# A change to a kernel

A Trainium2 kernel in Tile. Each change is traced through the code before it is run; then its result is given, and at the end why.

## The inputs

From the reference program:

~~~python
D_MODEL = 1024
BATCH = 1
SEQ = 512
DEPTH = 1
CHUNK = 64
EPS = 1e-6
A_HEADS = 8
A_DK = 128
A_DV = 256
CONV_W = 4
B_HEADS = 4
B_DK = 256
B_DV = 512
ROPE_BASE = 10000.0
D_FF = 4 * D_MODEL
A_QK = A_HEADS * A_DK
A_V = A_HEADS * A_DV
B_QK = B_HEADS * B_DK
B_V = B_HEADS * B_DV
IN_SIZES = (A_QK, A_QK, A_V, A_V, A_HEADS, A_HEADS, B_QK, B_QK, B_V, B_V, D_MODEL, D_MODEL)
D_IN = sum(IN_SIZES)
kernel_name = "hybrid_gdn_retention_sandwich_block"
_drawn_inputs = setup_inputs
def setup_inputs(seed: int = 0) -> dict:
    key = jax.random.key(seed)
    ks = jax.random.split(key, 16)
    L = DEPTH
    def nrm(k, shape, fan_in):
        return jax.random.normal(k, shape, jnp.float32) * fan_in ** -0.5
    def gain(k, shape):
        return 1.0 + 0.05 * jax.random.normal(k, shape, jnp.float32)
    x = jax.random.normal(ks[0], (BATCH, SEQ, D_MODEL), jnp.float32)
    dt = jnp.exp(jax.random.uniform(ks[8], (L, A_HEADS), jnp.float32,
                                    minval=math.log(1e-3), maxval=math.log(1e-1)))
    dt_bias = dt + jnp.log(-jnp.expm1(-dt))
    a_log = jnp.log(jax.random.uniform(ks[9], (L, A_HEADS), jnp.float32, minval=1.0, maxval=16.0))
    return {
        "x": x,
        "norm_mix_pre": gain(ks[1], (L, D_MODEL)),
        "norm_mix_post": gain(ks[2], (L, D_MODEL)),
        "norm_mlp_pre": gain(ks[3], (L, D_MODEL)),
        "norm_mlp_post": gain(ks[4], (L, D_MODEL)),
        "w_in": nrm(ks[5], (L, D_MODEL, D_IN), D_MODEL),
        "conv_a": nrm(ks[6], (L, CONV_W, 2 * A_QK + A_V), CONV_W),
        "a_log": a_log,
        "dt_bias": dt_bias,
        "norm_a": gain(ks[7], (L, A_DV)),
        "norm_b": gain(ks[10], (L, B_V)),
        "w_br_a": nrm(ks[11], (L, A_V, D_MODEL), A_V),
        "w_br_b": nrm(ks[12], (L, B_V, D_MODEL), B_V),
        "w_out": nrm(ks[13], (L, D_MODEL, D_MODEL), D_MODEL),
        "w_up": nrm(ks[14], (L, D_MODEL, D_FF), D_MODEL),
        "w_down": nrm(ks[15], (L, D_FF, D_MODEL), D_FF),
    }
def setup_inputs(seed=0):
    import zlib
    import numpy as np
    out = dict(_drawn_inputs(seed))
    spreads = {}
    factors = {}
    for name, (base, spread) in spreads.items():
        noise = np.random.default_rng([zlib.crc32(name.encode()), seed]).standard_normal(out[name].shape)
        drawn = base * np.exp(spread * noise) if base else spread * noise
        out[name] = __import__('jax').numpy.asarray(drawn.astype(out[name].dtype))
    for name, factor in factors.items():
        out[name] = (out[name] * factor).astype(out[name].dtype)
    return out
~~~

## The kernel

This version passes the check below. Parts that the changes do not touch are left out, as marked.

~~~python
import itertools
from contextlib import ExitStack
import numpy as np
import concourse.bass as bass
import concourse.tile as tile
from concourse import mybir
from concourse._compat import with_exitstack
F32 = mybir.dt.float32
F32R = mybir.dt.float32r
I32 = mybir.dt.int32
BF16 = mybir.dt.bfloat16
AF = mybir.ActivationFunctionType
ALU = mybir.AluOpType
PSUM = bass.MemoryType.PSUM
DRAM = bass.MemoryType.DRAM
P = 128
T = 512
D = 1024
EPS = 1e-6
OFF_QA, OFF_KA, OFF_VA, OFF_ZA = 0, 1024, 2048, 4096
OFF_BA = 6144
OFF_QB, OFF_KB, OFF_VB, OFF_GB = 6160, 7184, 8208, 10256
OFF_GA, OFF_GBR = 12304, 13328
DFF = 4096
# ... lines 25 to 35 left out
    same = (s // 64) == (t // 64)
# ... lines 37 to 49 left out
def hybrid_block_kernel(ctx: ExitStack, tc: tile.TileContext, a: dict, out: bass.AP):
# ... lines 51 to 55 left out
    cp = ctx.enter_context(tc.tile_pool(name="cp", bufs=1))
    ring = ctx.enter_context(tc.tile_pool(name="ring", bufs=3))
# ... lines 58 to 61 left out
    act = ctx.enter_context(tc.tile_pool(name="act", bufs=2))
    sm = ctx.enter_context(tc.tile_pool(name="sm", bufs=2))
    seen, passed = (sm.tile([1, 80], F32, tag=f"mark{i}", name="mark", bufs=1) for i in range(2))
    psm = ctx.enter_context(tc.tile_pool(name="psm", bufs=4, space=PSUM))
    psx = ctx.enter_context(tc.tile_pool(name="psx", bufs=4, space=PSUM))
    dr = ctx.enter_context(tc.tile_pool(name="dr", bufs=2, space=DRAM))
    def mm3(ps, lhs, rhs, first, last):
        lh, ll = lhs
        rh, rl = rhs
        nc.tensor.matmul(ps, lh, rh, start=first, stop=False)
        nc.tensor.matmul(ps, lh, rl, start=False, stop=False)
        nc.tensor.matmul(ps, ll, rh, start=False, stop=last)
    def weights(src, k0, nk, c0, ncols, keep=None, paced=True):
# ... lines 75 to 77 left out
        raw = pool.tile([P, 1024], F32, tag=tag, name="raw", bufs=2)
# ... lines 79 to 81 left out
        )
        copies, adds = trickle.pop(0) if paced and i >= 13 and trickle else ([], [])
        with tc.issue_after(load.ins):
            for copy in copies:
                copy()
        wts = split_weights(raw, n, nk, keep, 200 if i >= 6 else 0)
        for pair in adds:
            k = next(marks)
# ... lines 90 to 94 left out
    def accumulate(dst, src):
        tc.keep_in_program_order(nc.gpsimd.dma_start(dst, src, accum_op=ALU.add))
    def split_weights(raw, n, nk, keep=None, ahead=200):
        if keep is None:
            hi = ring.tile([P, 1024], F32R, tag="whi", name="whi")
            lo = ring.tile([P, 1024], F32R, tag="wlo", name="wlo")
        else:
            hi, lo = keep
        with tc.high_priority(ahead):
# ... lines 104 to 109 left out
    class BlockSums:
        def __init__(self, src, c1, c2, tag, krow0=0):
            def block(kh, c):
                rows = slice((krow0 + 4 * kh) * P, (krow0 + 4 * kh + 4) * P)
                return src[rows, c : c + 512].rearrange("(k p) c -> p k c", p=P)
            self.w12, self.first = block(0, c2), [block(0, c1), block(0, c1), block(1, c2), block(1, c1)]
            self.t = [dr.tile([P, 4, 512], F32, tag=f"{tag}{i}", name="sums", bufs=1) for i in range(4)]
        def copies(self):
            def copy(i, k):
                nc.sync.dma_start(self.t[i][:, k : k + 2, :], self.first[i][:, k : k + 2, :])
            return [lambda i=i, k=k: copy(i, k) for i in (2, 1, 3, 0) for k in (0, 2)]
        def adds(self):
            for i, k in itertools.product((2, 0, 1, 3), (0, 2)):
                src = (self.w12, self.t[2], self.w12, self.t[1])[i]
                yield self.t[i][:, k : k + 2, :], src[:, k : k + 2, :]
        def weights(self, i, ks, keep=None):
            return block_weights(self.t[i - 1][:, 2 * ks : 2 * ks + 2, :], keep)
    def block_weights(block, keep=None):
        n = next(loads)
        pool, tag = raw_pools[n % len(raw_pools)]
        raw = pool.tile([P, 1024], F32, tag=tag, name="raw", bufs=2)
        nc.sync.dma_start(raw.rearrange("p (k c) -> p k c", k=2), block)
        return split_weights(raw, 1024, 2, keep)
    def seven(src, c1, c2, sums, product, temp, out, krow0=0):
        def bank(pool):
            if pool is psx:
                return [psx.tile([P, T], F32, tag="dl", name="dl", bufs=3) for _ in range(2)]
            return [psm.tile([P, T], F32, tag="mm", name="mm") for _ in range(2)]
        def plain(pss, x, kh, c, first):
            for ks in range(2):
                product(pss, x, ks, weights(src, krow0 + 4 * kh + 2 * ks, 2, c, 512, paced=False), first)
        def summed(pss, x, i, first):
            for ks in range(2):
                product(pss, x, ks, sums.weights(i, ks), first)
# ... lines 144 to 168 left out
    def seven_rows(src, c1, c2, sums, product, temp, acc, done, keeps, krow0):
        def bank(pool, tag, bufs):
            return [pool.tile([P, T], F32, tag=tag, name=tag, bufs=bufs) for _ in range(2)]
        def plain(pss, x, kh, c, first):
            for ks in range(2):
                product(pss, x, ks, weights(src, krow0 + 4 * kh + 2 * ks, 2, c, 512, paced=False), first)
        def summed(pss, x, i, first):
            for ks in range(2):
                product(pss, x, ks, sums.weights(i, ks), first)
        def row_by_row(pss, x, i, first, then):
            wts = [sums.weights(i, ks, next(keeps)) for ks in range(2)]
            for t in range(2):
                for ks in range(2):
                    product(pss, x, ks, wts[ks], first, [t])
                then(t)
        def add(th, ch, u, op, rows=range(2)):
            for t in rows:
                dst = acc(2 * th + t, ch)
                nc.vector.tensor_tensor(dst, dst, u[t], op)
# ... lines 188 to 212 left out
        def right(t):
            with tc.high_priority(400):
                add(1, 1, d, ALU.subtract, [t])
        def left(t):
            with tc.high_priority(100):
                add(1, 0, d, ALU.add, [t])
            done(2 + t, (1, 0))
# ... lines 220 to 240 left out
    def feature_major(src, xs, c0, ncols, kts, krow0=0, paced=True):
        nf = ncols // P
        pss = [psm.tile([P, xs[0].shape[2]], F32, tag="mm", name="mm") for _ in range(nf)]
        step = 1024 // ncols
        for k0 in range(0, kts, step):
            wh, wl = weights(src, krow0 + k0, step, c0, ncols, paced=paced)
            for f in range(nf):
                fs = slice(f * P, (f + 1) * P)
                for kk in range(step):
                    kt = k0 + kk
                    mm3(
                        pss[f],
                        (wh[:, kk, fs], wl[:, kk, fs]),
                        (xs[0][:, kt, :], xs[1][:, kt, :]),
                        kt == 0,
                        kt == kts - 1,
                    )
        return pss
    def token_major(src, lhs, c0, kts, krow0=0):
        pss = [psm.tile([P, T], F32, tag="mm", name="mm") for _ in range(4)]
# ... lines 261 to 274 left out
    def x_tile(kt):
        return [x[:, kt, :] for x in xs]
    def rsqrt(xv, n, name):
        yi = sm.tile([P, n], I32, tag=f"rs_i{n}", name="rs_i")
        y = sm.tile([P, n], F32, tag=f"rs_{name}", name="rs_y")
        t = sm.tile([P, n], F32, tag=f"rs_t{n}", name="rs_t")
        nc.vector.tensor_scalar(yi, xv.bitcast(I32), 1, None, ALU.logical_shift_right)
        nc.vector.tensor_scalar(y.bitcast(I32), yi, -1, 1597463007, ALU.mult, ALU.add)
        for _ in range(3):
            nc.vector.scalar_tensor_tensor(t, y, -0.5, y, ALU.mult, ALU.mult)
            nc.vector.tensor_tensor(t, t, xv, ALU.mult)
            nc.vector.scalar_tensor_tensor(y, t, 1.5, y, ALU.add, ALU.mult)
        return y
    def split_from(ps, hi, lo, scale):
        done = nc.scalar.activation(hi, ps, AF.Copy, scale=scale)
        nc.vector.scalar_tensor_tensor(lo, ps, scale, hi, ALU.mult, ALU.subtract)
        return done
    cmat = cp.tile([P, 3 * P], F32, name="cmat")
    ident, tri = cmat[:, 0:P], cmat[:, P : 2 * P]
    ab = cp.tile([P, 16], F32, name="ab")
    ones = cp.tile([P, P], F32, name="ones")
    nc.vector.memset(ones, 1.0)
    later = cp.tile([P, P], F32R, name="later")
    vecs = cp.tile([P, 18], F32, name="vecs")
    convw = cp.tile([P, P], F32, name="convw")
    na, nb = vecs[:, 0:2], vecs[:, 2:18]
    def transpose(ps, src):
        nc.tensor.transpose(ps, src, ident)
    xs = [act.tile([P, 8, T], F32R, tag="actT", name="actT") for _ in range(2)]
    acc = cp.tile([P, 8, T], F32, name="acc")
    eg = cp.tile([P, 4, 8], F32, name="eg")
    neg_eg = cp.tile([P, 4, 8], F32, name="neg_eg")
    egl = cp.tile([P, 4, 8], F32, name="egl")
    beta = cp.tile([P, 4, 8], F32, name="beta")
    ghi = cp.tile([P, 4, 8], F32, name="ghi")
    glo = cp.tile([P, 4, 8], F32, name="glo")
    def root(v):
        n = v.shape[1]
        y = sm.tile([P, n], F32, tag=f"nr_y{n}", name="nr_y")
        nc.scalar.activation(y, v, AF.Sqrt)
        nc.vector.reciprocal(y, y)
        t = sm.tile([P, n], F32, tag=f"nr_t{n}", name="nr_t")
        nc.vector.scalar_tensor_tensor(t, y, -0.5, y, ALU.mult, ALU.mult)
        nc.vector.tensor_tensor(t, t, v, ALU.mult)
        nc.vector.scalar_tensor_tensor(y, t, 1.5, y, ALU.add, ALU.mult)
        return y
    def rows_to_features(xn, t, dst):
        tt = slice(t * P, (t + 1) * P)
        for half in range(2):
            ps = psx.tile([P, 4, P], F32, tag="dl", name="tr", bufs=3)
            for kk in range(4):
                k = half * 4 + kk
                transpose(ps[:, kk, :], xn[:, k * P : (k + 1) * P])
            ks = slice(half * 4, half * 4 + 4)
            nc.scalar.copy(dst[0][:, ks, tt], ps)
            nc.vector.tensor_tensor(dst[1][:, ks, tt], ps, dst[0][:, ks, tt], ALU.subtract)
    with tc.tile_pool(name="xp", bufs=2) as xp:
        one = xp.tile([1, P], F32, name="one", bufs=1)
        nc.vector.memset(one, 1.0)
        warm = xp.tile([P, T], BF16, name="warm", bufs=1)
        nc.vector.memset(warm, 0.0)
        first = xp.tile([1, 1], F32, name="first", bufs=1)
        nc.scalar.activation(first, one[:, 0:1], AF.Sqrt)
        nc.scalar.dma_start(ident, a["c_mat"][:, 0:P])
        wm_in = xp.tile([8, P], F32, name="wm_in", bufs=1)
        nc.scalar.dma_start(wm_in, a["norm_mix_pre"][0].rearrange("(k c) -> k c", c=P))
        pw = psx.tile([P, T], F32, tag="dl", name="dl", bufs=3)
        for _ in range(16):
            nc.tensor.matmul(pw, warm[:, 0:P], warm, start=True, stop=True)
        xts = [xp.tile([P, D], F32, tag="x", name="x", bufs=4) for _ in range(4)]
        wba = xp.tile([P, 8, 16], F32, name="wba", bufs=1)
        def normed(pair):
            for i in range(2):
                x = xts[2 * pair + i]
                junk = xp.tile([P, D], BF16, tag="junk", name="junk")
                v = xp.tile([P, 1], F32, tag="xv", name="xv")
# ... lines 351 to 353 left out
                for half in range(2):
                    xh = x[:, half * 512 : half * 512 + 512]
                    if half and i:
                        done = nc.scalar.activation(xh, xh, AF.Copy, scale=y)
                    else:
                        nc.vector.tensor_scalar(xh, xh, y, None, ALU.mult)
            return done
        def key_weights(k2):
            return weights(w_in, 2 * k2, 2, OFF_KA, 512)
        def load_rows(pair):
            for t in (2 * pair, 2 * pair + 1):
                nc.sync.dma_start(xts[t], x_d[t * P : (t + 1) * P, :])
# ... lines 366 to 368 left out
        vecs_in = xp.tile([P, P], F32, name="vecs_in")
# ... lines 370 to 372 left out
        conv_in = xp.tile([P, P], F32, name="conv_in")
# ... lines 374 to 376 left out
        wcol = xp.tile([P, 8], F32, name="wcol", bufs=1)
        pv = psx.tile([P, 4, P], F32, tag="dl", name="tr", bufs=3)
        nc.tensor.transpose(pv[:, 0, 0:8], wm_in, ident[0:8, 0:8])
        nc.vector.tensor_copy(wcol, pv[:, 0, 0:8])
        pba = psx.tile([P, 4, P], F32, tag="tr", name="pba", bufs=1).rearrange("p c n -> p (c n)")[0:32, :]
        pk0 = [psm.tile([P, T], F32, tag="mm", name="mm") for _ in range(4)]
        def token_features(pair):
            tt = slice(2 * pair * P, (2 * pair + 2) * P)
            done = []
            for k2 in range(4):
                ps = psx.tile([P, 2, 256], F32, tag="dl", name="tr", bufs=3)
# ... lines 388 to 395 left out
        def beta_decay(pair):
            tt = slice(256 * pair, 256 * pair + 256)
            for kt in range(8):
                for i in range(2):
                    nc.tensor.matmul(
                        pba[:, tt], wba2[:, kt, :], xs[i][:, kt, tt],
                        start=pair + kt + i == 0, stop=kt + i == 8, skip_group_check=pair == 1,
                    )
        def first_keys(k2, wts, pairs):
            for f, pair, kk in itertools.product(range(4), pairs, range(2)):
                tt = slice(256 * pair, 256 * pair + 256)
                fs = slice(f * P, (f + 1) * P)
                kt = 2 * k2 + kk
                for i in range(3):
                    nc.tensor.matmul(
                        pk0[f][:, tt], wts[i // 2][:, kk, fs], xs[i % 2][:, kt, tt],
                        start=pair + kt + i == 0, stop=kt + i == 9, skip_group_check=pair == 1,
                    )
# ... lines 414 to 419 left out
        wba2 = xp.tile([P, 8, 32], F32R, name="wba2", bufs=1)
# ... lines 421 to 426 left out
        pv = psx.tile([P, 4, P], F32, tag="dl", name="tr", bufs=3)
# ... lines 428 to 437 left out
        baT = xp.tile([32, T], F32, tag="baT", name="baT")
        nc.scalar.copy(baT, pba)
        pb = psx.tile([P, 4, P], F32, tag="dl", name="tr", bufs=3)
        for c in range(4):
            nc.tensor.transpose(pb[:, c, 0:32], baT[:, c * P : (c + 1) * P], ident[0:32, 0:32])
        ba = xp.tile([P, 4, 16], F32, tag="ba", name="ba")
# ... lines 444 to 448 left out
        z = xp.tile([P, 4, 8], F32, tag="sp_z", name="sp_z")
        dt_b = ab[:, 8:16].unsqueeze(1).to_broadcast([P, 4, 8])
        nc.vector.tensor_tensor(z, ba[:, :, 8:16], dt_b, ALU.add)
        e = xp.tile([P, 4, 8], F32, tag="sp_e", name="sp_e")
        nc.vector.scalar_tensor_tensor(e, z, -1.0, z, ALU.mult, ALU.max)
        nc.scalar.activation(e, e, AF.Exp, scale=-1.0)
        u = xp.tile([P, 4, 8], F32, tag="sp_u", name="sp_u")
        nc.vector.tensor_scalar(u, e, 1.0, None, ALU.add)
        lnu = xp.tile([P, 4, 8], F32, tag="sp_l", name="sp_l")
        nc.scalar.activation(lnu, u, AF.Ln)
        um1 = xp.tile([P, 4, 8], F32, tag="sp_m", name="sp_m")
# ... lines 460 to 464 left out
        ea = xp.tile([P, 8], F32, tag="sp_a", name="sp_a")
        tc.keep_in_program_order(nc.scalar.activation(ea, ab[:, 0:8], AF.Exp))
        g = xp.tile([P, 4, 8], F32, tag="sp_g", name="sp_g")
# ... lines 468 to 470 left out
        ghr = xp.tile([P, 4, 8], F32R, tag="sp_h", name="sp_h")
# ... lines 472 to 474 left out
        pg = psx.tile([P, 4, P], F32, tag="tr", name="tr", bufs=1)
# ... lines 476 to 484 left out
    def silu_rows(pss, zz):
        for t in range(4):
            th = zz[:, t, :]
            nc.scalar.activation(th, pss[t], AF.Tanh, scale=0.5)
            nc.vector.scalar_tensor_tensor(th, th, 1.0, pss[t], ALU.add, ALU.mult)
    def gate_rows(zz, o_t):
        for t in range(4):
            for ap, rs, cs in o_t(t):
                nc.vector.scalar_tensor_tensor(ap, ap, rs, zz[:, t, cs], ALU.mult, ALU.mult)
    def gated_features(o_t, norms):
        og = [act.tile([P, 4, T], F32R, tag="og", name="og") for _ in range(2)]
        for f in range(4):
            ps = psx.tile([P, 4, P], F32, tag="tr", name="tr", bufs=1)
            for t in range(4):
                transpose(ps[:, t, :], o_t.feature(t, f))
            split_from(ps.rearrange("p t c -> p (t c)"), og[0][:, f, :], og[1][:, f, :], norms(f))
        return og
    def branch_partial(w, og, krow0, paced=True):
        for half in range(2):
            yield half, feature_major(w, og, half * 512, 512, 4, krow0, paced)
    class Rows:
        def __init__(self, rows, feature):
            self.rows, self.feature = rows, feature
        def __call__(self, t):
            return self.rows(t)
    def conv_silu(ps, ch, dst, pool):
        raw = padded[next(convs) % 2]
        y = pool.tile([P, T], F32, tag="c_y", name="c_y", bufs=2)
        th = raw[:, 3 : T + 3]
        nc.scalar.copy(raw[:, 3 : T + 3], ps)
        def tap(j):
            return convw[:, j * 32 + ch : j * 32 + ch + 1]
# ... lines 517 to 524 left out
    def to_tokens(src):
        pt = psx.tile([P, 4, P], F32, tag="tr", name="tr", bufs=1)
        for c in range(4):
            transpose(pt[:, c, :], src[:, c * P : (c + 1) * P])
        return pt
    def sum_squares(pt, dst, junk):
        for c in range(4):
            nc.scalar.activation(junk[:, 0:P], pt[:, c, :], AF.Square, accum_out=dst[:, c : c + 1])
    def decays(h, pool, tag="dt", bufs=1):
        pd = psx.tile([P, T], F32, tag="dl", name="dl", bufs=3)
        for src in (ghi, glo):
            tg = pool.tile([P, 4, P], F32R, tag="tg", name="tg", bufs=2)
            for c in range(4):
                nc.scalar.activation(tg[:, c, :], tri, AF.Copy, scale=src[:, c, h : h + 1])
            nc.tensor.matmul(pd, later, tg.rearrange("p c n -> p (c n)"), start=src is ghi, stop=src is glo)
        dt = pool.tile([P, 4, P], F32, tag=tag, name="dt", bufs=bufs)
        nc.scalar.activation(dt, pd.rearrange("p (c n) -> p c n", c=4), AF.Exp)
        return dt
    def ya_partial(g2, og):
        for half, pss in branch_partial(w_br[0], og, 4 * g2, g2 < 3):
            for f in range(4):
                dst = acc[:, half * 4 + f, :]
                if g2 == 0:
                    nc.scalar.copy(dst, pss[f])
                else:
                    added = nc.vector.tensor_tensor(dst, dst, pss[f], ALU.add)
        return added if g2 else None
    with tc.tile_pool(name="pa", bufs=1) as pa:
        kf = pa.tile([P, 8, T], F32, name="kf")
        kd = pa.tile([P, 32, P], F32, name="kd")
        rt = pa.tile([P, 32, P], F32, name="rt")
        rinv = pa.tile([P, 32], F32, name="rinv")
        br = pa.tile([P, 32], F32, name="br")
        mt = acc.rearrange("p k t -> p (k t)").rearrange("p (n c) -> p n c", c=P)
        nc.gpsimd.memset(rt, 0.0)
        dt_d = dr.tile([8, P, 4, P], F32, tag="dt", name="dt_d", bufs=1)
        def keys(g4, pool, pss=None):
            ssk = pool.tile([P, 16], F32, tag="ssk", name="ssk")
            ns = slice(16 * g4, 16 * g4 + 16)
            pss = pss or feature_major(w_in, xs, OFF_KA + g4 * 512, 512, 8)
            for i in range(4):
                h = 4 * g4 + i
                conv_silu(pss[i], 8 + h, kf[:, h, :], pool)
                pt = to_tokens(kf[:, h, :])
                junk = pool.tile([P, 256], BF16, tag="junk", name="junk")
                sum_squares(pt, ssk[:, 4 * i : 4 * i + 4], junk)
                nc.scalar.copy(kd[:, 4 * h : 4 * h + 4, :], pt)
            nc.vector.tensor_scalar(ssk, ssk, EPS, None, ALU.add)
            r = rsqrt(ssk, 16, "k")
            beta_g = beta[:, :, 4 * g4 : 4 * g4 + 4].transpose([0, 2, 1])
            nc.vector.tensor_tensor(
                br[:, ns].rearrange("p (h c) -> p h c", h=4), beta_g, r.rearrange("p (h c) -> p h c", h=4), ALU.mult
            )
            nc.vector.tensor_tensor(br[:, ns], br[:, ns], r, ALU.mult)
            nc.vector.tensor_tensor(rinv[:, ns], r, ssk, ALU.mult)
            for i in range(4):
                h = 4 * g4 + i
                dt = decays(h, pool, "st", 2)
                pk = psx.tile([P, 4, P], F32, tag="dl", name="dl", bufs=3)
                for c in range(4):
                    kc = kf[:, h, c * P : (c + 1) * P]
                    nc.tensor.matmul(pk[:, c, :], kc, kc, start=True, stop=True)
                for c in range(4):
                    n = 4 * h + c
                    nc.vector.scalar_tensor_tensor(
                        mt[:, n, :], pk[:, c, :], br[:, n : n + 1], dt[:, c, :], ALU.mult, ALU.mult
                    )
                k4 = kd[:, 4 * h : 4 * h + 4, :]
                nc.vector.tensor_tensor(k4, k4, dt[:, :, P - 1 : P].to_broadcast([P, 4, P]), ALU.mult)
                nc.scalar.dma_start(dt_d[h], dt)
        def base_inverse(pool):
            scr_m, scr_r, scr_t = (dr.tile([4, 32, 1024], F32, tag=f"scr{i}", name="scr", bufs=1) for i in range(3))
            for b in range(4):
                bs = slice(32 * b, 32 * b + 32)
                nc.gpsimd.dma_start(scr_m[b].rearrange("n (m c) -> m n c", m=32), mt[bs, :, bs])
            mrb = act.tile([P, 2, 1024], F32, tag="og", name="mrb")
            mb, rb = mrb[:, 0, :], mrb[:, 1, :]
            nc.gpsimd.memset(rb, 0.0)
            nc.gpsimd.memset(rb[:, 0:1024:33], 1.0)
            nc.gpsimd.dma_start(mb, scr_m.rearrange("b n e -> (b n) e"))
            tmp = pool.tile([P, 256], F32, tag="vn", name="tmp")
            mb3 = mb.rearrange("p (m c) -> p m c", m=32)
            rb3 = rb.rearrange("p (c i) -> p c i", c=32)
            for j in range(31):
                nr, ni = 31 - j, j + 1
                t3 = tmp[:, : nr * ni].rearrange("p (c i) -> p c i", c=nr)
                nc.vector.tensor_tensor(
                    t3,
                    mb3[:, j, j + 1 : 32].unsqueeze(2).to_broadcast([P, nr, ni]),
                    rb3[:, j, 0:ni].unsqueeze(1).to_broadcast([P, nr, ni]),
                    ALU.mult,
                )
                nc.vector.tensor_tensor(rb3[:, j + 1 : 32, 0:ni], rb3[:, j + 1 : 32, 0:ni], t3, ALU.subtract)
            nc.vector.tensor_copy(mb3, rb3.transpose([0, 2, 1]))
            nc.gpsimd.dma_start(scr_t.rearrange("b n e -> (b n) e"), mb)
            nc.gpsimd.dma_start(scr_r.rearrange("b n e -> (b n) e"), rb)
            for b in range(4):
                bs = slice(32 * b, 32 * b + 32)
                nc.gpsimd.dma_start(rt[bs, :, bs], scr_t[b].rearrange("n (m c) -> m n c", m=32))
            return scr_r
        def double_blocks(pool, scr_r, m0):
            rn = pool.tile([P, 8, 64], F32, tag="qf", name="rn", bufs=2)
            nc.gpsimd.memset(rn, 0.0)
            for b in range(3):
                bs = slice(32 * b, 32 * b + 32)
                cs = slice(32 * (b % 2), 32 * (b % 2) + 32)
                nc.gpsimd.dma_start(
                    rn[bs, :, cs], scr_r[b, m0 : m0 + 8].rearrange("n (m c) -> m n c", m=32)
                )
            def bank(w):
                ps = psx.tile([P, T], F32, tag="dl", name="dl", bufs=3)
                return ps[:, : 8 * w].rearrange("p (n c) -> p n c", n=8)
            pairs = [(slice(b, b + 32), slice(b + 32, b + 64)) for b in (0, 64)]
            ns = slice(m0, m0 + 8)
            y = pool.tile([P, 8, 64], F32, tag="dt", name="y")
            p1 = bank(32)
            for n in range(8):
                for lo, hi in pairs:
                    nc.tensor.matmul(p1[hi, n, :], mt[lo, m0 + n, hi], rn[lo, n, 0:32], start=True, stop=True)
            for lo, hi in pairs:
                nc.vector.tensor_copy(y[hi, :, 0:32], p1[hi])
            p2 = bank(32)
            mid = slice(32, 64)
            for n in range(8):
                for lo, hi in pairs:
                    nc.tensor.matmul(p2[lo, n, :], y[hi, n, 0:32], rt[hi, m0 + n, hi], start=True, stop=True)
                nc.tensor.matmul(p2[mid, n, :], rt[mid, m0 + n, mid], y[mid, n, 0:32], start=True, stop=True)
            for lo, hi in pairs:
                nc.vector.tensor_scalar(rt[lo, ns, hi], p2[lo], -1.0, None, ALU.mult)
            hi = slice(32, 64)
            nc.vector.tensor_scalar(rn[hi, :, 0:32], p2[hi], -1.0, None, ALU.mult)
            lo, hi = slice(0, 64), slice(64, 128)
            p3 = bank(64)
            for n in range(8):
                nc.tensor.matmul(p3[hi, n, :], mt[lo, m0 + n, hi], rn[lo, n, :], start=True, stop=True)
            nc.vector.tensor_copy(y[hi], p3[hi])
            p4 = bank(64)
            for n in range(8):
                nc.tensor.matmul(p4[lo, n, :], y[hi, n, :], rt[hi, m0 + n, hi], start=True, stop=True)
            nc.vector.tensor_scalar(rt[lo, ns, hi], p4[lo], -1.0, None, ALU.mult)
        def values_queries(g2, pool):
            h0 = 2 * g2
            vt = pool.tile([P, 2, 4, 256], F32, tag="vt", name="vt", bufs=2)
            pss = feature_major(w_in, xs, OFF_VA + h0 * 256, 512, 8)
            for f in range(4):
                hh, half = f // 2, f % 2
                pt = to_tokens(conv_silu(pss[f], 16 + 2 * h0 + f, None, pool))
                nc.vector.tensor_tensor(
                    vt[:, hh, :, half * P : (half + 1) * P],
                    pt,
                    rinv[:, 4 * (h0 + hh) : 4 * (h0 + hh) + 4].unsqueeze(2).to_broadcast([P, 4, P]),
                    ALU.mult,
                )
            qf = pool.tile([P, 2, T], F32, tag="qf", name="qf", bufs=2)
            at = pool.tile([P, 8, P], F32, tag="at", name="at")
            ssq = pool.tile([P, 8], F32, tag="ssq", name="ssq", bufs=2)
            pss = feature_major(w_in, xs, OFF_QA + h0 * P, 256, 8)
            for hh in range(2):
                h = h0 + hh
                conv_silu(pss[hh], h, qf[:, hh, :], pool)
                junk = pool.tile([P, 256], BF16, tag="junk", name="junk")
                sum_squares(to_tokens(qf[:, hh, :]), ssq[:, 4 * hh : 4 * hh + 4], junk)
                dt = pool.tile([P, 4, P], F32, tag="dt", name="dt")
                nc.gpsimd.dma_start(dt, dt_d[h])
                pk = psx.tile([P, 4, P], F32, tag="dl", name="dl", bufs=3)
                for c in range(4):
                    cs = slice(c * P, (c + 1) * P)
                    nc.tensor.matmul(pk[:, c, :], kf[:, h, cs], qf[:, hh, cs], start=True, stop=True)
                nc.vector.tensor_tensor(at[:, 4 * hh : 4 * hh + 4, :], pk, dt, ALU.mult)
            nc.gpsimd.affine_select(
                at, at, pattern=[[0, 8], [1, P]], compare_op=ALU.is_ge, fill=0.0, base=0, channel_multiplier=-1
            )
            nc.vector.tensor_scalar(ssq, ssq, EPS, None, ALU.add)
            rq = pool.tile([P, 8], F32, tag="rq", name="rq", bufs=2)
            nc.vector.tensor_scalar(rq, rsqrt(ssq, 8, "q"), float(P) ** -0.5, None, ALU.mult)
            return vt, qf, at, rq
        def recurrence(g2, vq, pool):
            vt, qf, at, rq = vq
            h0 = 2 * g2
            sso = pool.tile([P, 8], F32, tag="sso", name="sso")
            state = None
            def bank():
                return psx.tile([P, 2, 256], F32, tag="dl", name="dl", bufs=3)
            for c in range(4):
                cs = slice(c * P, (c + 1) * P)
                nn = [4 * (h0 + hh) + c for hh in range(2)]
                vx = vt[:, :, c, :]
                if c:
                    ks = bank()
                    for hh in range(2):
                        nc.tensor.matmul(ks[:, hh, :], kf[:, h0 + hh, cs], state[:, hh, :], start=True, stop=True)
                    for hh in range(2):
                        nc.vector.scalar_tensor_tensor(
                            vx[:, hh, :], ks[:, hh, :], neg_eg[:, c, h0 + hh : h0 + hh + 1], vx[:, hh, :],
                            ALU.mult, ALU.add,
                        )
# ... lines 721 to 723 left out
                vn = pool.tile([P, 2, 256], F32, tag="vn", name="vn")
# ... lines 725 to 727 left out
                if c < 3:
# ... lines 729 to 731 left out
                    state = pool.tile([P, 2, 256], F32, tag="st", name="st", bufs=2)
                    if c:
                        for hh in range(2):
                            nc.vector.scalar_tensor_tensor(
                                state[:, hh, :], prev[:, hh, :], egl[:, c, h0 + hh : h0 + hh + 1], pc[:, hh, :],
                                ALU.mult, ALU.add,
                            )
                    else:
                        nc.vector.tensor_copy(state, pc)
                if c:
                    qs = bank()
                    for hh in range(2):
                        nc.tensor.matmul(qs[:, hh, :], qf[:, hh, cs], prev[:, hh, :], start=True, stop=True)
                    for hh in range(2):
                        nc.scalar.activation(
                            vx[:, hh, :], qs[:, hh, :], AF.Copy, scale=eg[:, c, h0 + hh : h0 + hh + 1]
                        )
                po = bank()
                for hh in range(2):
                    nc.tensor.matmul(po[:, hh, :], at[:, 4 * hh + c, :], vn[:, hh, :], start=True, stop=True)
                if c:
                    nc.vector.tensor_tensor(vx, vx, po, ALU.add)
                else:
                    nc.vector.tensor_copy(vx, po)
                for hh in range(2):
                    junk = sm.tile([P, 416], BF16, tag="junk", name="junk", bufs=1)[:, :256]
# ... lines 758 to 760 left out
            v = pool.tile([P, 8], F32, tag="ov", name="ov")
# ... lines 762 to 764 left out
            rstd = pool.tile([P, 8], F32, tag="rstd", name="rstd", bufs=2)
            nc.vector.scalar_tensor_tensor(rstd, rsqrt(v, 8, "o"), 0.5, rq, ALU.mult, ALU.mult)
            return Rows(
                lambda t: [
                    (vt[:, hh, t, :], rstd[:, hh * 4 + t : hh * 4 + t + 1], slice(hh * 256, hh * 256 + 256))
                    for hh in range(2)
                ],
                lambda t, f: vt[:, f // 2, t, (f % 2) * P : (f % 2 + 1) * P],
            )
        def gate_values(g2, pool):
            pss = token_major(w_in, x_tile, OFF_ZA + g2 * 512, 8)
            zz = pool.tile([P, 4, T], F32, tag="zz", name="zz")
            silu_rows(pss, zz)
            return zz
        vg_sums = [BlockSums(w_in, OFF_VB + h * 512, OFF_GB + h * 512, f"vg{h}") for h in range(4)]
        copies = [copy for sums in vg_sums for copy in sums.copies()]
        adds = [pair for sums in vg_sums for pair in sums.adds()]
        trickle.extend(([copy], []) for copy in copies[:10])
        trickle.extend((copies[k : k + 2], []) for k in range(10, 32, 2))
        trickle.append(([], []))
        trickle.extend(([], [pair]) for pair in adds[:24])
        with tc.tile_pool(name="pa2", bufs=1) as pa2:
            padded = [pa2.tile([P, T + 27], F32, name=f"c_raw{i}") for i in range(2)]
            convs = itertools.count()
            for raw in padded:
                nc.gpsimd.memset(raw[:, 0:3], 0.0)
            keys(0, pa2, pk0)
            keys(1, pa2)
            scr = base_inverse(pa2)
            vq = values_queries(0, pa2)
            zz = gate_values(0, pa2)
            double_blocks(pa2, scr, 0)
            og = None
            for g2 in range(4):
                rows = recurrence(g2, vq, pa2)
                if g2 == 0:
                    double_blocks(pa2, scr, 8)
                if g2 < 3:
                    vq = values_queries(g2 + 1, pa2)
                if g2 == 1:
                    double_blocks(pa2, scr, 16)
                    double_blocks(pa2, scr, 24)
                if g2:
                    zz = gate_values(g2, pa2)
                gate_rows(zz, rows)
                if g2:
                    ya_partial(g2 - 1, og)
                og = gated_features(rows, lambda f: na[:, f % 2 : f % 2 + 1])
        prev = og
    with tc.tile_pool(name="pb", bufs=1) as pb_:
        rope = pb_.tile([P, 2, T], F32, name="rope")
        nc.gpsimd.dma_start(rope, a["c_rope"])
        cos, sin = rope[:, 0, :], rope[:, 1, :]
        accb = acc
        down_sums = [BlockSums(w_down, 0, 512, f"dn{g}", 8 * g) for g in range(4)]
        assert not trickle
        copies, pairs = [sums.copies() for sums in down_sums], [list(sums.adds()) for sums in down_sums]
        trickle.extend(([copy], [pair]) for copy, pair in zip(copies[0], adds[24:]))
        for pair, copy in zip(pairs[0], copies[1]):
            trickle.extend([([], [pair]), ([copy], [])])
        trickle.extend(([], [pair]) for pair in pairs[1])
        trickle.extend(([copy], []) for copy in copies[2][:2])
        trickle.extend(([], []) for _ in range(8))
# ... lines 828 to 831 left out
        ya_d = dr.tile([P, 8, T], F32, tag="ya", name="ya_d", bufs=1)
        def tmp(name):
            return pb_.tile([P, T], F32, tag="tm", name=name, bufs=8)
        def quarter(kh, th):
            return [x[:, 4 * kh : 4 * kh + 4, 256 * th : 256 * th + 256] for x in xs]
        quarters = {"11": quarter(0, 0), "12": quarter(1, 0), "22": quarter(1, 1)}
        def feature_sums():
            full = [pb_.tile([P, 2, 4, 256], F32, tag=f"vr{i}", name="full") for i in range(2)]
# ... lines 840 to 847 left out
            for i, a in enumerate((a22, a11, a21, a12)):
                s = pb_.tile([P, 2, 4, 256], F32R, tag=f"xs{i}", name="xsum")
# ... lines 850 to 852 left out
        def values_and_gates(sums, c1, c2, g, out1, out2):
            def out(th, ch, ps, u=None, op=None):
                for t in range(2):
                    row = 2 * th + t
                    if ch:
                        nc.vector.tensor_tensor(g[:, row, :], ps[t], u[t], op)
                        out2(row)
                    elif u is None:
                        out1(row, ps[t])
                    else:
                        nc.vector.tensor_tensor(u[t], ps[t], u[t], op)
                        out1(row, u[t])
            seven(w_in, c1, c2, sums, row_product(quarters), lambda name: [tmp(name) for _ in range(2)], out)
        def rotary(pss, dst):
            r = [tmp("ro") for _ in range(4)]
            nc.vector.tensor_tensor(r[0], pss[0], cos, ALU.mult)
            nc.vector.tensor_tensor(r[2], pss[0], sin, ALU.mult)
            nc.vector.tensor_tensor(r[1], pss[1], sin, ALU.mult)
            nc.vector.tensor_tensor(r[3], pss[1], cos, ALU.mult)
            nc.vector.tensor_tensor(r[0], r[0], r[1], ALU.subtract)
            nc.vector.tensor_tensor(r[2], r[2], r[3], ALU.add)
            for i in range(2):
                nc.scalar.copy(dst[0][:, i, :], r[2 * i])
                nc.vector.tensor_tensor(dst[1][:, i, :], r[2 * i], dst[0][:, i, :], ALU.subtract)
        def scores(h, between=lambda: None):
            dec = pb_.tile([P, T], F32, tag="dec", name="dec")
            nc.gpsimd.dma_start(dec, a["c_decay"][h])
            qs, ks = (pb_.tile([P, 2, 2, T], F32R, tag=nm, name=nm) for nm in ("qr", "kr"))
# ... lines 881 to 885 left out
            for i in range(4):
                t0 = min(i * P, 256)
                n = T - t0
                ps = psx.tile([P, T], F32, tag="dl", name="dl", bufs=3)
# ... lines 890 to 900 left out
                sh, sl = (pb_.tile([P, n2], F32R, tag=f"s{i}{j}", name="s") for j in range(2))
# ... lines 902 to 905 left out
        def outputs(h, scs):
            vs = [pb_.tile([P, 4, T], F32R, tag=f"vr{i}", name="vr") for i in range(2)]
            gs = pb_.tile([P, 4, T], F32, tag="kr", name="gs")
            def value(t, p):
                nc.scalar.copy(vs[0][:, t, :], p)
                nc.vector.tensor_tensor(vs[1][:, t, :], p, vs[0][:, t, :], ALU.subtract)
            def gate(t):
                g = gs[:, t, :]
                th = tmp("g_t")
                nc.scalar.activation(th, g, AF.Tanh, scale=0.5)
                nc.vector.scalar_tensor_tensor(g, th, 1.0, g, ALU.add, ALU.mult)
            values_and_gates(vg_sums[h], OFF_VB + h * 512, OFF_GB + h * 512, gs, value, gate)
            o = pb_.tile([P, 4, T], F32, tag="qr", name="o")
            ss = pb_.tile([P, 4], F32, tag="oss", name="oss")
            for j in range(4):
                ps = psx.tile([P, T], F32, tag="dl", name="dl", bufs=3)
# ... lines 922 to 932 left out
            v = pb_.tile([P, 4], F32, tag="ov", name="ov")
            nc.vector.tensor_scalar(v, ss, 1.0 / 512, EPS, ALU.mult, ALU.add)
            rstd = pb_.tile([P, 4], F32, tag="rstd", name="rstd")
# ... lines 936 to 941 left out
        def gate_product(off, half):
            return feature_major(w_in, xs, off + half * 512, 512, 8)
        turned = [prev]
        def turn(h, rows):
            turned[0] = gated_features(rows, lambda f: nb[:, 4 * h + f : 4 * h + f + 1])
        for h in range(4):
            scs = scores(h, (lambda: turn(h - 1, rows)) if h else (lambda: None))
            prev = turned[0]
            if h == 0:
                with tc.issue_after(ya_partial(3, prev).ins):
                    feature_sums()
                for half in range(2):
# ... lines 954 to 959 left out
                    nc.gpsimd.dma_start(ya_d[:, half * 4 : half * 4 + 4, :], acc[:, half * 4 : half * 4 + 4, :])
            else:
                for half, pss in branch_partial(w_br[1], prev, 4 * (h - 1)):
                    for f in range(4):
                        dst = accb[:, half * 4 + f, :]
                        if h == 1:
                            nc.scalar.copy(dst, pss[f])
                        else:
                            nc.vector.tensor_tensor(dst, dst, pss[f], ALU.add)
            if h == 0:
# ... lines 970 to 973 left out
        for half in range(2):
            ya.append(pb_.tile([P, 4, T], F32, tag=f"xs{2 + half}", name="ya"))
            nc.gpsimd.dma_start(ya[half], ya_d[:, half * 4 : half * 4 + 4, :])
        for half in range(2):
# ... lines 978 to 981 left out
            tbt = pb_.tile([P, 4, T], F32, tag=f"xs{half}", name="tb")
# ... lines 983 to 990 left out
        mix = [act.tile([P, 8, T], F32R, tag="actT", name="actT") for _ in range(2)]
# ... lines 992 to 1000 left out
    with tc.tile_pool(name="pm", bufs=1) as pm:
        def broadcast_row(vec, tag):
            w = pm.tile([P, D], F32, tag=tag, name=tag)
            nc.gpsimd.dma_start(w, vec.partition_broadcast(P))
            return w
        def features(tag):
            w = pm.tile([P, 2, 4, 256], F32R, tag=tag, name="fsum")
            return [w[:, 0], w[:, 1]]
# ... lines 1009 to 1011 left out
        x2_d = dr.tile([4, P, D], F32, tag="x2", name="x2_d", bufs=1)
        hn = [pm.tile([P, 8, T], F32R, tag=f"hn{i}", name="hn") for i in range(2)]
        def row_tiles(src, lhs, krow0, keeps, done):
            kept = {}
            for tiles in ((0, 1), (2,), (3,)):
                pss = [[psm.tile([P, T], F32, tag="mm", name="mm") for _ in range(2)] for _ in tiles]
                def product(i, half, kt):
                    wh, wl = kept[kt]
                    xh, xl = lhs(kt)
                    tt = slice(tiles[i] * P, (tiles[i] + 1) * P)
                    hs = slice(half * 512, half * 512 + 512)
                    mm3(pss[i][half], (xh[:, tt], xl[:, tt]), (wh[:, 0, hs], wl[:, 0, hs]), kt == 0, kt == 7)
                if len(tiles) == 2:
                    for kt in range(8):
# ... lines 1026 to 1028 left out
                        for i in range(2):
                            for half in range(2):
                                product(i, half, kt)
                else:
                    for half in range(2):
                        for kt in range(8):
# ... lines 1035 to 1038 left out
        def norm_halves(parts, order=(0, 1)):
            ss = sm.tile([P, 2], F32, tag="nh_s", name="nh_s")
            v = sm.tile([P, 2], F32, tag="nh_v", name="nh_v")
            for half in order:
                p, then = parts[half]
                junk = pm.tile([P, 512], BF16, tag="junk", name="junk", bufs=2)
                nc.scalar.activation(junk, p, AF.Square, accum_out=ss[:, half : half + 1])
                then(half)
            s1, s2 = (ss[:, half : half + 1] for half in order)
            nc.vector.tensor_scalar(v[:, 0:1], s1, 1.0 / D, EPS, ALU.mult, ALU.add)
            nc.vector.scalar_tensor_tensor(v[:, 1:2], s2, 1.0 / D, v[:, 0:1], ALU.mult, ALU.add)
            return root(v[:, 1:2])
        def add_normed(x, parts, w, fw, order=(0, 1)):
            def weigh(half):
                nc.vector.tensor_tensor(fw[:, hss[half]], parts[half], w[:, hss[half]], ALU.mult)
            y = norm_halves([(p, weigh) for p in parts], order)
            for half in range(2):
                xh = x[:, hss[half]]
                nc.vector.scalar_tensor_tensor(xh, fw[:, hss[half]], y, xh, ALU.mult, ALU.add)
        for t in range(4):
            nc.gpsimd.dma_start(x2[:, t, :], x_d[t * P : (t + 1) * P, :])
        def keep_pair(w):
            w = w.rearrange("p k t -> p (k t)")
            return w[:, 0:1024], w[:, 1024:2048]
        keeps = [None] * 3
        keeps += [keep_pair(act.tile([P, 4, T], F32R, tag="og", name="keep")) for _ in range(2)]
        keeps += [keep_pair(pm.tile([P, 4, T], F32R, tag=f"fs{i}", name="keep")) for i in range(3)]
        def mix_done(t, ps):
            xn = pm.tile([P, D], F32, tag="ym", name="fw", bufs=2)
            add_normed(x2[:, t, :], ps, wpost, xn)
            y = norm_halves([(x2[:, t, hs], lambda half: None) for hs in hss])
            for half in range(2):
                hs = hss[half]
                nc.vector.scalar_tensor_tensor(xn[:, hs], x2[:, t, hs], y, wmlp[:, hs], ALU.mult, ALU.mult)
            rows_to_features(xn, t, hn)
            nc.gpsimd.dma_start(x2_d[t], x2[:, t, :])
# ... lines 1075 to 1083 left out
        def ff_up(grp):
            fr = [pm.tile([P, 4, T], F32, tag=f"fr{half}", name="fr") for half in range(2)]
            q11 = act.tile([P, 2, 4, 256], F32R, tag="og", name="q11")
            q1 = act.tile([P, 2, 4, T], F32R, tag="actT", name="q1")
            for half in range(2):
                c0 = grp * 1024 + half * 512
                for tt in [slice(0, 256), slice(256, 512)] if grp + half == 0 else [slice(0, T)]:
                    pss = feature_major(w_up, [h[:, :, tt] for h in hn], c0, 512, 8)
                    for f in range(4):
# ... lines 1093 to 1095 left out
                        if half:
                            hi, lo, src = q1[:, 0, f, :], q1[:, 1, f, :], r
                        elif tt.start == 0:
                            hi, lo, src = q11[:, 0, f, :], q11[:, 1, f, :], fr[0][:, f, 0:256]
                        else:
                            continue
                        nc.scalar.copy(hi, src)
# ... lines 1103 to 1109 left out
        def ff_sums(fr, quarters):
            a11, a21 = fr[0][:, :, 0:256], fr[0][:, :, 256:512]
            a12, a22 = fr[1][:, :, 0:256], fr[1][:, :, 256:512]
            nc.vector.tensor_tensor(a22, a21, a22, ALU.subtract)
            nc.vector.tensor_tensor(a21, a11, a21, ALU.subtract)
            nc.vector.tensor_tensor(a11, a22, a11, ALU.subtract)
            nc.vector.tensor_tensor(a12, a12, a11, ALU.add)
            for i, x in ((1, a11), (0, a22), (2, a21), (3, a12)):
                s = features(f"fs{i}")
                nc.scalar.copy(s[0], x)
                nc.vector.tensor_tensor(s[1], x, s[0], ALU.subtract)
                quarters[f"s{i + 1}"] = s
        def pair_of(name):
            pair = pm.tile([P, 2, T], F32, tag="ym", name=name, bufs=2)
            return [pair[:, i, :] for i in range(2)]
        def ff_down(grp, quarters):
            def out(th, ch, ps, u=None, op=None):
                for t in range(2):
                    dst = facc[:, 2 * th + t, hss[ch]]
                    if grp == 0:
                        if u is None:
                            nc.scalar.copy(dst, ps[t])
                        else:
                            nc.vector.tensor_tensor(dst, ps[t], u[t], op)
                    else:
                        nc.vector.tensor_tensor(dst, dst, ps[t], ALU.add)
                        if u is not None:
                            nc.vector.tensor_tensor(dst, dst, u[t], op)
# ... lines 1138 to 1145 left out
        xr = pm.tile([P, 4, D], F32, tag="hn0", name="xr")
        fws = act.tile([P, 2, D], F32, tag="og", name="fws")
        spare = pm.tile([P, 8, T], F32R, tag="hn1", name="keep")
        spare = [spare[:, 4 * i : 4 * i + 4, :] for i in range(2)]
        spare += [pm.tile([P, 4, T], F32R, tag=f"fr{i}", name="keep") for i in range(2)]
        for t in range(4):
            nc.gpsimd.dma_start(xr[:, t, :], x2_d[t])
        def ff_done(t, order):
            add_normed(xr[:, t, :], [facc[:, t, hs] for hs in hss], wpost, fws[:, t % 2, :], order)
            for half in range(2):
                eng = nc.scalar if half else nc.sync
                eng.dma_start(out[0, t * P : (t + 1) * P, hss[half]], xr[:, t, hss[half]])
        seven_rows(
# ... lines 1159 to 1162 left out
_INS = [
# ... lines 1164 to 1166 left out
def kernel(**inputs):
# ... lines 1168 to 1173 left out
    for name, v in given.items():
        arrays[f"in_{name}_dram"] = v
        aps[name] = nc.dram_tensor(
            f"in_{name}_dram", v.shape, mybir.dt.from_np(v.dtype), kind="ExternalInput"
        ).ap()
    out = nc.dram_tensor("out_0_dram", (1, T, D), F32, kind="ExternalOutput").ap()
# ... lines 1180 to 1184 left out
~~~

## The check

Each version is built for the chip and then run in the instruction-level simulator with its race detector on. The run must end, and the outputs must be finite and agree with the reference within bounds. A version can fail by a data race, a semaphore race, a deadlock, NaN or inf, wrong values, a read of memory that it has not written, or a refusal by the build. The simulator fills memory that was never written with NaN and refuses most reads of bytes that still belong to an earlier tile. Tile gives a tile its slot at its first write; tiles of one tag take their slots in the order in which the code first writes them, while other ready work may be reordered; a deadlock over slots is found when the kernel is built.

## Change 1, to the kernel above

~~~diff
--- before.py
+++ after.py
@@ -623,7 +623,7 @@
                 nc.gpsimd.dma_start(rt[bs, :, bs], scr_t[b].rearrange("n (m c) -> m n c", m=32))
             return scr_r
         def double_blocks(pool, scr_r, m0):
-            rn = pool.tile([P, 8, 64], F32, tag="qf", name="rn", bufs=2)
+            rn = pool.tile([P, 8, 64], F32, tag="tg", name="rn", bufs=2)
             nc.gpsimd.memset(rn, 0.0)
             for b in range(3):
                 bs = slice(32 * b, 32 * b + 32)
@@ -662,7 +662,7 @@
             for n in range(8):
                 nc.tensor.matmul(p4[lo, n, :], y[hi, n, :], rt[hi, m0 + n, hi], start=True, stop=True)
             nc.vector.tensor_scalar(rt[lo, ns, hi], p4[lo], -1.0, None, ALU.mult)
-        def values_queries(g2, pool):
+        def values(g2, pool):
             h0 = 2 * g2
             vt = pool.tile([P, 2, 4, 256], F32, tag="vt", name="vt", bufs=2)
             pss = feature_major(w_in, xs, OFF_VA + h0 * 256, 512, 8)
@@ -675,6 +675,9 @@
                     rinv[:, 4 * (h0 + hh) : 4 * (h0 + hh) + 4].unsqueeze(2).to_broadcast([P, 4, P]),
                     ALU.mult,
                 )
+            return vt
+        def queries(g2, vt, pool):
+            h0 = 2 * g2
             qf = pool.tile([P, 2, T], F32, tag="qf", name="qf", bufs=2)
             at = pool.tile([P, 8, P], F32, tag="at", name="at")
             ssq = pool.tile([P, 8], F32, tag="ssq", name="ssq", bufs=2)
@@ -791,8 +794,9 @@
             keys(0, pa2, pk0)
             keys(1, pa2)
             scr = base_inverse(pa2)
-            vq = values_queries(0, pa2)
+            vq = queries(0, values(0, pa2), pa2)
             zz = gate_values(0, pa2)
+            vt = values(1, pa2)
             double_blocks(pa2, scr, 0)
             og = None
             for g2 in range(4):
@@ -800,8 +804,8 @@
                 if g2 == 0:
                     double_blocks(pa2, scr, 8)
                 if g2 < 3:
-                    vq = values_queries(g2 + 1, pa2)
-                if g2 == 1:
+                    vq = queries(g2 + 1, vt if g2 == 0 else values(g2 + 1, pa2), pa2)
+                if g2 == 0:
                     double_blocks(pa2, scr, 16)
                     double_blocks(pa2, scr, 24)
                 if g2:
~~~

### Trace

1. The diff, hunk by hunk.
 - Hunk 1: `rn` in `double_blocks` moves from tag `qf` to tag `tg` of the same pool, `bufs=2`.
 - Hunks 2 and 3: `values_queries` is cut into `values(g2, pool)`, which returns `vt`, and `queries(g2, vt, pool)`, which makes `qf`, `at`, `ssq` and `rq`.
 - Hunk 4: `vq = queries(0, values(0, pa2), pa2)`; a new `vt = values(1, pa2)` stands between `gate_values(0, pa2)` and `double_blocks(pa2, scr, 0)`.
 - Hunk 5: in the loop, `queries(1)` takes the early `vt`; the calls with m0 = 16 and 24 move from trip 1 to trip 0.

2. Slot size and count of `tg`. `decays` makes `tg` as [128, 4, 128] F32R, 512 × 4 = 2048 bytes per partition, `bufs=2`. `rn` is [128, 8, 64] F32, 512 × 4 = 2048 bytes. The tag's size stays 2048 and its count 2. Tag `qf` still holds [128, 2, 512] F32, 4096 bytes, twice. SBUF does not grow. Is a change of dtype in a slot a trouble? `rn` is a tile of its own, used only as F32 by `memset`, DMA, `tensor_scalar` and fp32 matmuls, so no F32R operand reads bytes written under the name `rn`.

3. First-write order on `tg`. In `pa2`, printed users are `decays(h, pool, "st", 2)` inside `keys`: 8 heads × 2 = 16 tiles. Then come rn(0), rn(8), rn(16), rn(24). rn(0) takes the slot of head 7's `ghi` tile, whose last reader is the `nc.tensor.matmul(pd, later, ...)` of that head. rn(16) takes rn(0)'s slot, whose last reader is the p3 matmul of `double_blocks(0)`. Could a holder of `tg` wait on a later `tg` tile? `rn` needs only `scr_r`, `mt`, `rt`, `y` and `dl` banks, all made earlier or inside the same call. No cycle arises here.

4. Is `rn` fully written? `nc.gpsimd.memset(rn, 0.0)` covers all 512 columns before the three DMAs into `rn[bs, :, cs]`. Stale `tg` bytes are never read. GpSimd writing SBUF is legal, and the operand shape is unchanged.

5. `qf` without `rn`. Old order: qf0, rn, rn, qf1 and so on, in 2 slots. New order: qf0, qf1, qf2, qf3. qf2 reuses qf0's slot; qf0's last read is `nc.tensor.matmul(qs[...], qf[:, hh, cs], ...)` in recurrence(0), issued before queries(1). By queries(2), in trip 1, qf0 is dead. Fine.

6. `vt`, `bufs=2`: this is the tightest spot, as two are now held early. vt0 is written by values(0), vt1 by values(1) before the loop. Trip 0: recurrence(0) updates vt0 in place, `gate_rows` scales it, `gated_features(rows, ...)` reads it through `feature`. Is any third `vt` first written before that? The expression `vt if g2 == 0 else values(g2 + 1, pa2)` makes none at g2 = 0. Trip 1: recurrence(1) uses vt1, then values(2) writes vt2 in vt0's slot, after trip 0's `gated_features` in code. Trip 2: values(3) takes vt1's slot, whose readers ended with trip 1. Trip 3 makes none. Never more than two are live.

7. Does the right `vt` reach each recurrence? `queries` returns `vt, qf, at, rq`; `recurrence` unpacks the same four. Head indices: values(1) uses h0 = 2, queries(1) h0 = 2. The `Rows` lambdas close over the local `vt` of `recurrence`, not over the outer name, so the outer `vt` cannot swap beneath them. `queries` defines its own `h0`. `rinv`, read by values(1) at 4·(2+hh), was completed by `keys(0)` (heads 0 to 3).

8. PSUM in values(1). `feature_major` takes four `mm` banks out of four. The banks of gate_values(0) are read by `silu_rows(pss, zz)`, before values(1), and release in order. `to_tokens` takes the single `tr` bank each time, read by the multiply into `vt`. The `c_y` tile of `conv_silu` has two slots and feeds `to_tokens` at once. (Parts of `conv_silu` and `token_major` are left out.) Padded buffers: 4 then 2 convs per group, alternating; an order change only changes dependencies that Tile tracks.

9. Moved `double_blocks(16)` and `(24)`. They read `mt` and `rt` at columns 16 to 31 and `scr_r`. `mt` is written in `keys`, `rt`'s diagonal blocks and `scr_r` in `base_inverse`; all precede. `mt` aliases `acc`: who overwrites it? `ya_partial(0, og)` runs in trip 1 behind `if g2:`. The old place was just before that write; the new one is earlier still. recurrence(2) and (3), which use heads 4 to 7, come later. So every inverse is finished before its user.

10. Tags shared by the moved calls. `y` lies in `dt`, `bufs=1`, 2048 bytes like the [128, 4, 128] `dt`. New order: dt, dt (queries 0), y0, y8, dt, dt (queries 1), y16, y24, dt, dt (queries 2). Each `dt` is dead after `nc.vector.tensor_tensor(at[...], pk, dt, ALU.mult)`; each `y` after p4. The `dl` banks have 3 slots; in `double_blocks` p1 is read before p2 is written, so at most two are live, and no `dl` tile of queries(1) or recurrence(0) survives its call.

11. `at`, `bufs=1`: at1 is written in queries(1), after recurrence(0) read at0 into `po`. values(1) does not make `at`, so the early call cannot block on it. That is why the split matters; had `queries` moved too, at1 would have come before at0's use.

12. Weights and trickle. Paced loads: values(1) moves before the loop, but the count of loads stays the same. The entries pop in list order, copies before adds, so the `assert not trickle` sees the same total. The body of `weights` with `marks` is partly left out; its index goes by load number, not by caller, as far as printed.

13. Engine order. The GpSimd queue gets the rn memsets and DMAs for 16 and 24 before trip 1's `affine_select`; all their sources exist by then. `keep_in_program_order` binds accumulating DMAs, whose data are the BlockSums in DRAM, unrelated to `rn`. No wait is removed, since Tile produces them from accesses.

14. Weighing. No fault emerges. The riskiest new access is vt1 being held through all of trip 0 with only two `vt` slots; it is closed by `vt if g2 == 0 else values(g2 + 1, pa2)`, which delays vt2 until vt0 is read out. Next is the `tg` sharing, closed by equal size and by `keys` ending before. The forecast is a pass, with residual doubt about the left-out pacing code.

Verdict before the run: it passes the check (chance of passing: 90 in 100).

### Result

The version passed the check.

## Why change 1 passed

A near version deadlocked:

~~~text
DeadlockException: Deadlock detected!
Tile rn_2257 (needed by I-2258, InstMemset from kernel.py::627) is waiting for a slot of tag 'tg' of pool 'pa2' (bufs=2); all of that tag's slots are held by rn_1987, rn_2184.
Tile dt_1961 (needed by I-1962, InstDMACopy from kernel.py::688) is waiting for a slot of tag 'dt' (without tag= or offset=, a tile's tag is its name) of pool 'pa2' (bufs=1); all of that tag's slots are held by dt_1935.
Tile at_1850 (needed by I-1942, InstTensorTensor from kernel.py::693) is waiting for a slot of tag 'at' (without tag= or offset=, a tile's tag is its name) of pool 'pa2' (bufs=1); all of that tag's slots are held by at_1392.
[cut]
~~~

From that version to this one:

~~~diff
--- before.py
+++ after.py
@@ -663,5 +663,5 @@
                 nc.tensor.matmul(p4[lo, n, :], y[hi, n, :], rt[hi, m0 + n, hi], start=True, stop=True)
             nc.vector.tensor_scalar(rt[lo, ns, hi], p4[lo], -1.0, None, ALU.mult)
-        def values_queries(g2, pool):
+        def values(g2, pool):
             h0 = 2 * g2
             vt = pool.tile([P, 2, 4, 256], F32, tag="vt", name="vt", bufs=2)
@@ -676,4 +676,7 @@
                     ALU.mult,
                 )
+            return vt
+        def queries(g2, vt, pool):
+            h0 = 2 * g2
             qf = pool.tile([P, 2, T], F32, tag="qf", name="qf", bufs=2)
             at = pool.tile([P, 8, P], F32, tag="at", name="at")
@@ -792,7 +795,7 @@
             keys(1, pa2)
             scr = base_inverse(pa2)
-            vq = values_queries(0, pa2)
+            vq = queries(0, values(0, pa2), pa2)
             zz = gate_values(0, pa2)
-            later_vq = values_queries(1, pa2)
+            vt = values(1, pa2)
             double_blocks(pa2, scr, 0)
             og = None
@@ -801,7 +804,6 @@
                 if g2 == 0:
                     double_blocks(pa2, scr, 8)
-                    vq = later_vq
-                elif g2 < 3:
-                    vq = values_queries(g2 + 1, pa2)
+                if g2 < 3:
+                    vq = queries(g2 + 1, vt if g2 == 0 else values(g2 + 1, pa2), pa2)
                 if g2 == 0:
                     double_blocks(pa2, scr, 16)
~~~

The rule: a slot frees only after its tile's last use, and, from the check's text, tiles of one tag are first written in code order. Tags `at` and `dt` each have `bufs=1`.

In the near version `later_vq = values_queries(1, pa2)` stood before `double_blocks(pa2, scr, 0)` and `recurrence(0)`. The second `at` (at_1850) waited for at_1392, whose readers are the `po` matmuls of `recurrence(0)`. The blocked `nc.vector.tensor_tensor(at[:, 4 * hh : 4 * hh + 4, :], pk, dt, ALU.mult)` (I-1942) is the reader of dt_1935, the first `dt` of that early call, so dt_1961, the second, waited too. The `y` of `double_blocks(0)`, also tag `dt`, comes behind both. Without `y` its blocks of `rt` are not finished, and p2, which reads `y`, cannot be written. The `po` banks of `recurrence(0)` share tag `dl` with p2 and come after it in code order, so the readers of at_1392 cannot run. That closes the cycle. The waiting rn_2257 is likely a consequence: both `tg` slots are held by earlier `rn` tiles.

Here only `vt = values(1, pa2)` is early, and it makes neither `at` nor `dt`. `queries` runs after `recurrence(0)`, so the order in `dt` is queries 0, y0, y8, queries 1, y16, y24. `vt` has two slots, and vt2 comes only in trip 1. The original kernel also called `values_queries(g2 + 1, pa2)` after `recurrence`.

On a chip. No chip run of this version is shown, and a pass in the simulator leaves that open.

The trace in hindsight. Step 11 decided it: `at` has `bufs=1`, `values` makes none, and an early `queries` would put at1 before at0's use. It stopped short of the next link: the blocked multiply also holds `dt`, which the message shows against dt_1961, and so against `y0` behind it; step 10 has the safe `dt` order. Recounts agree: 16 `tg` tiles before `rn`, 2048 bytes each, at most two `vt` live. Step 14 ranked the `vt` hold first, while the near run shows `at` and `dt` as the tighter place. Steps 8 and 12 rested partly on left-out lines (`conv_silu`, `token_major`, `weights`); the pass settles those doubts for the simulator only.

To carry over. When a producer call is hoisted over its consumer, list each tag it first writes that may have no free slot left, and check that the consumer freeing that slot does not, itself or through a chain of data and slots, need a later tile of a tag the blocked call holds or has still to first write, as `recurrence(0)` needed `y`, of tag `dt`, here.
